# A change to a kernel

A Trainium2 kernel in raw Bass. Each change is traced through the code before it is run; then its result is given, and at the end why.

## The inputs

From the reference program:

~~~python
D_MODEL = 1024
BATCH = 1
SEQ = 2048
DEPTH = 2
N_MIXERS = 2
N_GLA = (DEPTH + 1) // 2
N_POOL = DEPTH // 2
GLA_HEADS = 4
GLA_KD = D_MODEL // 2
GLA_VD = D_MODEL
GLA_DK = GLA_KD // GLA_HEADS
GLA_DV = GLA_VD // GLA_HEADS
GLA_GATE_RANK = 16
GLA_GATE_NORMALIZER = 16.0
GLA_CHUNK = 64
GLA_IN = 2 * GLA_KD + 2 * GLA_VD + GLA_GATE_RANK
POOL_EXPAND = 2
POOL_WIDTH = POOL_EXPAND * D_MODEL
POOL_WINDOWS = (2, 4, 8, 16)
POOL_GROUPS = len(POOL_WINDOWS)
POOL_GW = POOL_WIDTH // POOL_GROUPS
DEEPNORM_ALPHA = (2.0 * DEPTH) ** 0.25
DEEPNORM_BETA = (8.0 * DEPTH) ** -0.25
LN_EPS = 1e-5
RMS_EPS = 1e-6
kernel_name = "gla_pool_interleaved_deepnorm"
_drawn_inputs = setup_inputs
def setup_inputs(seed: int = 0) -> dict:
    key = jax.random.key(seed)
    ks = jax.random.split(key, 16)
    f32 = jnp.float32
    nrm = lambda k, s, sc: (jax.random.normal(k, s, f32) * sc)
    return {
        "x": jax.random.normal(ks[0], (BATCH, SEQ, D_MODEL), f32),
        "gla_w_in": nrm(ks[1], (N_GLA, D_MODEL, GLA_IN), D_MODEL ** -0.5),
        "gla_w_gk": nrm(ks[2], (N_GLA, GLA_GATE_RANK, GLA_KD), GLA_GATE_RANK ** -0.5),
        "gla_b_gk": nrm(ks[3], (N_GLA, GLA_KD), 0.02),
        "gla_norm_w": 1.0 + nrm(ks[4], (N_GLA, GLA_DV), 0.02),
        "gla_w_out": nrm(ks[5], (N_GLA, GLA_VD, D_MODEL), GLA_VD ** -0.5 * DEEPNORM_BETA),
        "pool_w_in": nrm(ks[6], (N_POOL, D_MODEL, 2 * POOL_WIDTH), D_MODEL ** -0.5),
        "pool_w_grp": nrm(ks[7], (N_POOL, POOL_GROUPS, POOL_GW, POOL_GW), POOL_GW ** -0.5),
        "pool_b_grp": nrm(ks[8], (N_POOL, POOL_GROUPS, POOL_GW), 0.02),
        "pool_scale": 1.0 + nrm(ks[9], (N_POOL, POOL_WIDTH), 0.02),
        "pool_w_out": nrm(ks[10], (N_POOL, POOL_WIDTH, D_MODEL), POOL_WIDTH ** -0.5 * DEEPNORM_BETA),
        "ln_g": 1.0 + nrm(ks[11], (DEPTH, D_MODEL), 0.02),
        "ln_b": nrm(ks[12], (DEPTH, D_MODEL), 0.02),
    }
def setup_inputs(seed=0):
    import zlib
    import numpy as np
    out = dict(_drawn_inputs(seed))
    spreads = {}
    factors = {'gla_b_gk': 8.0, 'gla_norm_w': 8.0, 'pool_b_grp': 8.0, 'pool_scale': 8.0}
    for name, (base, spread) in spreads.items():
        noise = np.random.default_rng([zlib.crc32(name.encode()), seed]).standard_normal(out[name].shape)
        drawn = base * np.exp(spread * noise) if base else spread * noise
        out[name] = __import__('jax').numpy.asarray(drawn.astype(out[name].dtype))
    for name, factor in factors.items():
        out[name] = (out[name] * factor).astype(out[name].dtype)
    return out
~~~

## The kernel

This version passes the check below. Parts that the changes do not touch are left out, as marked.

~~~python
import concourse.bass as bass
from concourse import mybir
from contextlib import ExitStack
F32 = mybir.dt.float32
F32R = mybir.dt.float32r
I32 = mybir.dt.int32
ALU = mybir.AluOpType
ACT = mybir.ActivationFunctionType
ds = bass.ds
P = 128
SEQ = 2048
D = 1024
KT = D // P
HEADS = 4
DK = 128
DV = 256
CHUNK = 64
GATE_RANK = 16
GATE_NORMALIZER = 16.0
NT = SEQ // P
BLK = 512
NB = SEQ // BLK
KD = HEADS * DK
VD = HEADS * DV
# ... lines 25 to 27 left out
GW = POOL_W // GROUPS
GT = GW // P
# ... lines 30 to 34 left out
SBUF_START, SBUF_END = 16512, 229344
PRODUCTS = 7
HALF_K = KT // 2
PREPARED = 2
ORDER = (1, 5, 6, 2, 7, 3, 4)
DMA = 16
SQUARE = 32
QUADS = P // SQUARE
class Program:
    ROWS = 2
    QKV_LOADS = 4
    KN_STORED = (2 * HEADS - 1) * 2 * QUADS + 2
    def __init__(self, nc, ctx, a):
        self.nc, self.at, self.a = nc, SBUF_START, a
        sems = lambda name, n: [ctx.enter_context(nc.semaphore(f"{name}{i}")) for i in range(n)]
        self.ps = ctx.enter_context(nc.psum_tensor("banks", [P, 8, BLK], F32))
        scratch = lambda name, shape: nc.dram_tensor(name, shape, F32).ap()
        self.w_fused = scratch("w_fused", [MT, P, KT, P])
        self.x_in = scratch("x_in", [2, 8, P, KT // 2, BLK])
# ... lines 54 to 61 left out
        self.ident = self.place("ident", [P, P])
# ... lines 63 to 79 left out
        self.out_hi_at, self.at = self.at, self.at + KT * D * 4
# ... lines 81 to 83 left out
        self.at = self.ln_at
        self.b_hi, self.b_lo, self.b_raw = {}, {}, {}
# ... lines 86 to 94 left out
        self.qkv0_end, self.at = self.at, self.qkv0_at
        self.in_raw0 = self.place("in_raw0", [P, 2 * KT, P])
        self.in_end = self.at
# ... lines 98 to 104 stand in the diff
        self.place_qkv(1)
# ... lines 106 to 113 left out
        self.w_end = self.at
        self.w_hi_done, self.w_lo_done, self.last_copied = (sems(n, 1)[0] for n in ("w_hi_done", "w_lo_done", "last_copied"))
# ... lines 116 to 119 left out
        self.rows_at = SBUF_END - 4 * D * 4
        self.at = self.rows_at
        self.rows = [self.place(f"rows{s}", [P, D]) for s in range(self.ROWS)]
        self.rows_loaded = sems("rows_loaded", self.ROWS)
        self.at = self.rows_at + 2 * D * 4
# ... lines 125 to 130 stand in the diff
        self.pair_loaded = sems("pair_loaded", 2)
    def place(self, name, shape, dtype=F32):
        size = 4
        for n in shape[1:]:
            size *= n
        t = self.nc.alloc_sbuf_tensor_at(name, shape, dtype, offset=self.at)
        self.at += (size + 31) // 32 * 32
        return t
    def place_qkv(self, s):
        self.q[s] = self.place(f"q{s}", [P, HEADS, 2 * P])
        for name, tiles in (("k2", self.k2), ("kn", self.kn)):
            tiles[s] = self.place(f"{name}{s}", [P, KD])
        self.v[s] = self.place(f"v{s}", [P, VD])
# ... lines 144 to 154 stand in the diff
            sp.dma_start(self.kn_tiles[first:first + HALF_K, :, cols].rearrange("t (b i) j -> i t b j", i=SQUARE),
                         src[a * SQUARE:(a + 1) * SQUARE, :].rearrange("i (t b j) -> i t b j", b=QUADS, j=SQUARE)
# ... lines 157 to 160 left out
        for dst, src in ((self.k2, self.k2_tiles), (self.kn, self.kn_tiles)):
# ... lines 162 to 168 left out
    def load_pair(self, sp, raw, m, s):
        z_src = self.a["pool_w_in"][0].rearrange("(k p) c -> p k c", p=P)
        sp.dma_start(raw[:, 0:KT, :], self.w_fused[m]).then_inc(self.pair_loaded[s], DMA)
        sp.dma_start(raw[:, KT:2 * KT, :], z_src[:, :, m * P + POOL_W:(m + 1) * P + POOL_W]
                     ).then_inc(self.pair_loaded[s], DMA)
    def load_out_rows(self, sp, n):
        src = self.a["gla_w_out"][0].rearrange("(k p) c -> p k c", p=P)
        sp.dma_start(self.out_raw[:, 2 * n:2 * n + 2, :], src[:, 2 * n:2 * n + 2, :]).then_inc(self.out_loaded[n], DMA)
    def load_norm(self, sp):
        for ln, src in ((self.ln_g, self.a["ln_g"]), (self.ln_b, self.a["ln_b"])):
            sp.dma_start(ln[:], src[0:1, :].to_broadcast([P, D])).then_inc(self.ln_loaded, DMA)
def split_product(nc, out, a_hi, a_lo, b_hi, b_lo, first, last):
    nc.tensor.matmul(out, a_hi, b_hi, start=first, stop=False, skip_group_check=True)
# ... lines 182 to 193 stand in the diff
    p.at = p.in_end
    w_in = [p.place(f"p_in{s}", [P, GW]) for s in range(IN)]
# ... lines 196 to 234 stand in the diff
        def constants(dve):
# ... lines 236 to 255 left out
        with nc.Block() as block:
            @block.sync
            def _(sp):
                def load_in(n):
                    if n >= IN:
# ... lines 261 to 285 stand in the diff
                            sp.wait_ge(g_lo, (g - 1) * GT + c + 1)
                        sp.dma_start(w_grp[:, c, :], src_grp[:, g, c, :]).then_inc(grp_loaded[c], DMA)
                def store(n):
                    sp.wait_ge(copied, n + 1)
                    store_fused(sp, n)
                load_in(0)
# ... lines 292 to 314 stand in the diff
                nc.gpsimd.memset(p.ident[:], 0.0).then_inc(pool_done, 1)
                pool.wait_ge(pool_done, 1)
                nc.gpsimd.affine_select(out=p.ident[:], in_=p.ident[:], compare_op=ALU.not_equal, fill=1.0,
                                        base=0, pattern=[[-1, P]], channel_multiplier=1).then_inc(pool_done, 1)
# ... lines 319 to 337 left out
                for k in range(HALF_K):
                    nc.gpsimd.tensor_tensor(t4[:, k, :], b21[:, k, :], t2[:, k, :], ALU.subtract).then_inc(b_summed, 1)
                r = p.in_raw0
# ... lines 341 to 347 stand in the diff
                nc.gpsimd.tensor_tensor(s2[:], s1[:], a11, ALU.subtract).then_inc(w_summed, 1)
                pool.wait_ge(w_summed, 3)
                nc.gpsimd.tensor_tensor(s4[:], a12, s2[:], ALU.subtract)
            @block.tensor
            def _(pe):
                def turn(n):
                    pe.wait_ge(in_loaded[n % IN], (n // IN + 1) * DMA)
                    if n >= 2:
                        pe.wait_ge(lo, n - 1)
                    for c in range(GT):
# ... lines 358 to 371 stand in the diff
                pe.wait_ge(pool_done, 2)
                warm(WARM[0])
                turn(0)
                warm(WARM[1])
# ... lines 376 to 383 stand in the diff
                        pe.wait_ge(copied, n - 1)
                    for c in range(GT):
# ... lines 386 to 393 left out
            def _(act):
# ... lines 395 to 404 left out
                for n in range(TILES):
# ... lines 406 to 412 left out
                    if n == 0:
                        for c in range(GT):
# ... lines 415 to 426 stand in the diff
                        nc.scalar.activation(p.b_hi[j][:, rows, :], p.b_raw[j][:, rows, :], ACT.Copy).then_inc(b_hi_done, 1)
                    if n in W_PARTS_AT:
                        o = W_PARTS_AT[n]
# ... lines 430 to 436 stand in the diff
                copy_out(TILES - 2)
            @block.vector
            def _(dve):
# ... lines 440 to 443 left out
                for n in range(TILES):
# ... lines 445 to 448 left out
                    if n == 0:
                        for c in range(GT):
                            grp_part(0, c)
                    if n == 1:
# ... lines 453 to 458 stand in the diff
                        nc.vector.tensor_tensor(p.w_lo[ORDER[o]][:], (p.in_raw0[:, 0:HALF_K, :], p.sums[0][:])[o],
                                                p.w_hi[ORDER[o]][:].bitcast(F32), ALU.subtract).then_inc(p.w_lo_done, 1)
                    if n >= FIRST_PART:
                        j, rows = part(n)
# ... lines 463 to 469 left out
def project(nc, p, a, last_copy, last_store):
    V_STEPS = NT // 2
    EPOCH = V_STEPS
    STEPS = 3 * EPOCH
# ... lines 474 to 476 left out
    HALF_CHUNKS = HALF // CHUNK
    POS = {j: n for n, j in enumerate(ORDER)}
    PAIR_ROWS = 2 * GATE_RANK
    RANK_ROWS = 3 * PAIR_ROWS
# ... lines 481 to 488 left out
    KN_STORES = 2 * QUADS
    GK_PART_AT = {0: (0, 3), 1: (2, 3), 2: (4, 3), 3: (5, 3)}
    SILU_AT = {0: (1, 4), 1: (2, 4), 2: (5, 2), 3: (8, 5)}
# ... lines 492 to 497 stand in the diff
    x_hi, x_lo, x_raw = p.b_hi, p.b_lo, p.b_raw
    p.at = p.in_end
    raws = [p.in_raw0, p.place("h_raw1", [P, 2 * KT, P])]
    s1, s2, s3, s4 = p.sums
    p.at = p.head_at
# ... lines 503 to 509 left out
    g_at = p.at = p.w_end
    g_main = p.place("h_g_main", [P, 4, BLK])
    u2 = p.place("h_u2", [P, BLK])
    rank_raw = p.place("h_rank_raw", [P, KT, GATE_RANK])
# ... lines 514 to 517 left out
    p.at = p.head_at
    rank_w = p.place("h_rank_w", [P, KT, RANK_ROWS], F32R)
    p.at = p.head_at
    v_out = [p.place(f"h_v_out{s}", [P, 2, D]) for s in range(2)]
    assert p.at == alt_at
# ... lines 523 to 531 stand in the diff
    kn_last = p.place("h_kn_last", [P, 2, BLK])
    p.g_main, p.kn_last = g_main, kn_last
    held = []
    def sem(name):
        held.append(nc.alloc_semaphore("h_" + name))
        return held[-1]
    pair_loaded, g_stored = p.in_loaded, p.g_stored
    q_stored, k_stored, kn_stored = p.q_stored, p.k_stored, p.kn_stored
    x_loaded = [sem(f"x_loaded{n}") for n in range(PRODUCTS)]
    v_stored = [sem(f"v_stored{s}") for s in range(2)]
# ... lines 542 to 557 stand in the diff
        return "v" if i < V_STEPS else UNITS[i % EPOCH][0]
# ... lines 559 to 567 left out
    def parts_to(i, n):
        return sum(not native(c, o) for c in range(i + 1) for o in range(PRODUCTS) if (c, o) <= (i, n))
# ... lines 570 to 572 left out
    def column(i, b):
        name, h = UNITS[i % EPOCH]
        return h * DK + b * KD if name == "qk" else 2 * KD + VD + h * DV + b * P
    def bank(i, j):
        return p.ps[:, i % 2 * 3 + {1: 0, 2: 0, 6: 1, 7: 1, 4: 1, 5: 2, 3: 2}[j], :]
    def weights(i, j):
        r = raws[i % 2]
        return {1: r[:, 0:HALF_K, :], 2: r[:, HALF_K:KT, :], 4: r[:, KT + HALF_K:2 * KT, :],
# ... lines 581 to 589 stand in the diff
            return x[:, k, :]
# ... lines 591 to 603 left out
    gk_ps = p.ps[:, 6:8, :].rearrange("p b t -> p (b t)")
# ... lines 605 to 611 left out
    with nc.Block() as block:
# ... lines 613 to 624 stand in the diff
                             ).then_inc(x_loaded[n], DMA)
            def load_gk(m):
                h = m % HEADS
                if m:
                    sp.wait_ge(gk_lo, m)
# ... lines 630 to 645 stand in the diff
                             ).then_inc(terms_stored, DMA)
# ... lines 647 to 654 left out
            def store(scratch, m, col, n, src, stored):
                first = (m // HEADS * 2 + n) * HALF_K
# ... lines 657 to 674 left out
            def load_columns():
                with nc.allow_non_contiguous_dma(reason="small parameter vectors as columns"):
                    for dst, src in ((p.b_gk, a["gla_b_gk"][0].rearrange("(h d) -> d h", d=P)),
                                     (p.norm_w, a["gla_norm_w"][0].rearrange("(j d) -> d j", d=P)),
# ... lines 679 to 693 stand in the diff
                    if n == -1 and 1 <= i <= V_STEPS:
                        store_v(i - 1, 1)
                    if n == -1 and i and i % EPOCH == 0:
                        load_x(e - 1, PRODUCTS - 1)
# ... lines 698 to 724 stand in the diff
                            store_x_terms(i + 1)
# ... lines 726 to 756 left out
        def _(pe):
# ... lines 758 to 827 left out
            def turn_keys():
# ... lines 829 to 831 left out
                for n in range(2):
                    for c in range(HALF_K):
# ... lines 834 to 852 stand in the diff
                        gate_rows(m)
# ... lines 854 to 856 left out
        def _(act):
# ... lines 858 to 865 left out
            def turn_hi(e, n):
# ... lines 867 to 869 left out
                nc.scalar.activation(x_hi[j][:], x_raw[j][:], ACT.Copy).then_inc(x_hi_done, 1)
            def gates_free(m):
# ... lines 872 to 878 stand in the diff
                else:
                    act.wait_ge(terms_stored, V_STEPS * DMA)
# ... lines 881 to 891 left out
            def copy_u2(i):
                act.wait_ge(product_mm, PRODUCTS * i + POS[6] + 1)
                if kind(i) == "v":
                    if i >= 2:
                        act.wait_ge(v_stored[i % 2], i // 2 * 2 * DMA)
# ... lines 897 to 903 stand in the diff
                    dst = g_main[:, 1, :]
# ... lines 905 to 926 left out
            def copy_c11(i):
                act.wait_ge(product_mm, PRODUCTS * i + POS[2] + 1)
                nc.scalar.activation(v_out[i % 2][:, 0, N1], bank(i, 2), ACT.Copy).then_inc(c11_copied, 1)
# ... lines 930 to 943 stand in the diff
                    act.wait_ge(q_stored, 2 * HEADS * half * DMA)
                for r in range(3):
                    nc.scalar.activation(rank_w[:, :, r * PAIR_ROWS:r * PAIR_ROWS + GATE_RANK], rank_raw[:], ACT.Copy
# ... lines 947 to 969 left out
            def exps(m):
                h, first = m % HEADS, m // HEADS * HALF_CHUNKS
# ... lines 972 to 1013 left out
            for i in range(STEPS):
                for n in range(-1, PRODUCTS - 1):
# ... lines 1016 to 1029 left out
                        hi_part(i + 1, n)
                    elif i:
# ... lines 1032 to 1041 stand in the diff
                        rank_parts(i // EPOCH - 1)
# ... lines 1043 to 1055 left out
        def _(pool):
            def sums_read(i, j):
                if native(i - 1, POS[j]):
                    pool.wait_ge(w_hi_done, PRODUCTS * (i - 1) + POS[j] + 1)
                else:
# ... lines 1061 to 1067 stand in the diff
                sums_read(i, 6)
                nc.gpsimd.tensor_tensor(s2[:], s1[:], a11, ALU.subtract).then_inc(w_summed, 1)
# ... lines 1070 to 1077 left out
        def _(dve):
            def lo_part(i, n):
                if i >= STEPS or native(i, n):
                    return
                j = ORDER[n]
                dve.wait_ge(w_hi_done, PRODUCTS * i + n + 1)
                nc.vector.tensor_tensor(w_lo[j][:], weights(i, j), w_hi[j][:].bitcast(F32), ALU.subtract
                                        ).then_inc(w_lo_done, 1)
# ... lines 1086 to 1100 left out
            def add_c12(i):
# ... lines 1102 to 1107 left out
                nc.vector.tensor_tensor(dst, bank(i, 3), dst, ALU.add).then_inc(c12_added, 1)
            def x_terms(i, part):
                r = raws[i % 2]
# ... lines 1111 to 1117 stand in the diff
                else:
                    dve.wait_ge(x_summed, 4 * i + 1)
                    nc.vector.tensor_tensor(t2, b22, t1, ALU.subtract).then_inc(x_summed, 1)
                    dve.wait_ge(x_summed, 4 * i + 3)
                    nc.vector.tensor_tensor(t4, b21, t2, ALU.subtract).then_inc(x_summed, 1)
            def rank_parts(half):
                for r in range(3):
                    dve.wait_ge(rank_hi, 3 * half + r + 1)
                    first = r * PAIR_ROWS
# ... lines 1127 to 1129 left out
            def rank_round(half):
                for n in range(2):
                    dve.wait_ge(rank_rounded, 2 * half + n + 1)
                    rows, cols = slice(2 * PAIR_ROWS, RANK_ROWS), slice(n * BLK, (n + 1) * BLK)
                    nc.vector.tensor_tensor(rank[rows, cols], p.ps[rows, 6 + n, :], rank[rows, cols].bitcast(F32),
                                            ALU.subtract).then_inc(rank_ready, 1)
            def gk_part(m):
                dve.wait_ge(gk_hi, m + 1)
                rows = slice(PAIR_ROWS, 2 * PAIR_ROWS)
# ... lines 1139 to 1193 left out
            def norm_of(m):
                g = gates(m)
                dve.wait_ge(silu, 3 * m + 3)
                dve.wait_ge(columns, 4 * DMA)
# ... lines 1198 to 1204 stand in the diff
            for i in range(STEPS):
                for n in range(-1, PRODUCTS - 1):
# ... lines 1207 to 1219 left out
                    if n >= 0:
                        lo_part(i + 1, n)
                    elif i:
# ... lines 1223 to 1228 stand in the diff
                        log_min(m)
# ... lines 1230 to 1241 left out
def attend_and_norm(nc, p, a, phase):
    ln_g, ln_b, raw, ln_loaded = p.ln_g, p.ln_b, p.out_raw, p.ln_loaded
    p.at = p.out_hi_at
# ... lines 1245 to 1247 left out
    q, k2, kn, v, in_loaded = p.q, p.k2, p.kn, p.v, p.qkv_loaded
# ... lines 1249 to 1257 left out
    p.at = square_at
    sum_hi, sum_lo = p.place("a_sum_hi", [P, KD], F32R), p.place("a_sum_lo", [P, KD], F32R)
    p.at = sum_at
# ... lines 1261 to 1263 left out
    p.at = p.qkv0_end
# ... lines 1265 to 1269 left out
    p.at = p.qkv_end
# ... lines 1271 to 1278 left out
    p.at = p.mix_raw_at
    v_hi0, v_lo0, v_hi1, v_lo1 = (p.place(f"a_v_{n}", [P, VD], F32R) for n in ("hi0", "lo0", "hi1", "lo1"))
    v_hi, v_lo = [v_hi0, v_hi1], [v_lo0, v_lo1]
    p.at = p.out_end
    stage_rows = [p.place("a_stage_rows0", [P, 2, 2 * P])]
    assert p.at <= p.mix_raw_at
    p.at = p.keep_at
    stage_rows.append(p.place("a_stage_rows1", [P, 2, 2 * P]))
    stage_a, stage_b, stage_t = p.stage_a, p.stage_b, p.stage_t
    sem = lambda name: phase.enter_context(nc.semaphore("a_" + name))
# ... lines 1289 to 1298 left out
        sem(n) for n in (
            "w_hi_done", "w_lo_done", "zeroed", "scored", "masked", "kv_mm", "states", "o_mm", "squared", "summed",
            "rms_mid", "rms_done", "o_read", "gated_done", "o_hi_done", "o_lo_done", "y_mm", "y_read", "stats_done",
            "moments_done", "rstd_done", "shifted", "normed", "out_done", "kv_hi_done",
            "kv_lo_done", "sum_hi_done", "sum_lo_done"))
# ... lines 1304 to 1310 left out
    STAGED = NT // 2
# ... lines 1312 to 1335 left out
        def load_x(t, s):
            sp.dma_start(x[s][:], a["x"][0][ds(t * P, P), :]).then_inc(x_loaded[s], DMA)
# ... lines 1338 to 1747 left out
def pool_mix_and_out(nc, p, a, out_dram, phase):
    HALF = SEQ // 2
    HT = HALF // P // 2
    MIX, OUT = 2 * MT, NT
    STEPS = MIX + OUT
# ... lines 1753 to 1760 left out
    TERMS = (5, 6, 7, 4)
# ... lines 1762 to 1768 left out
        at = p.at
        x_lo[j] = p.place(f"m_x_lo{j}", [P, HALF_K, BLK], F32R)
        p.at = at
# ... lines 1772 to 1774 left out
    p.at = p.mix_at
# ... lines 1776 to 1781 left out
    p.at = p.out_hi_at
# ... lines 1783 to 1791 left out
    p.at = p.scores_at
    raw = [p.pair_raw0, p.place("m_pair_raw1", [P, 2 * KT, P])]
# ... lines 1794 to 1796 left out
    p.at = p.kn_at
# ... lines 1798 to 1802 left out
    p.at = p.qkv0_end
# ... lines 1804 to 1813 left out
    p.at = shared_at
    first_raw = p.place("m_first_raw", [P, HALF_K, BLK])
    p.at = shared_at
    res = [p.place(f"m_res{s}", [P, 2, D]) for s in range(3)]
    assert p.at <= p.mix_raw_at
    p.at = p.rows_at
    res.append(p.place("m_res3", [P, 2, D]))
    rows, rows_loaded = p.rows, p.rows_loaded
    stage_a, stage_b, stage_t = p.stage_a, p.stage_b, p.stage_t
    p.at = p.rows_at
    out_rows = p.place("m_out_rows", [P, 2, D])
    out_terms = p.place("m_out_terms", [P, 4, BLK])
    p.at = p.rows_at
    ahead = [p.place(f"m_ahead{n}", [P, HALF_K, BLK]) for n in range(PRELOADED)]
    p.at = p.rows_at
    ln_g, ln_b = p.place("m_ln_g", [P, D]), p.place("m_ln_b", [P, D])
    sem = lambda name: phase.enter_context(nc.semaphore("m_" + name))
    stored, pair_loaded = p.mixed_stored, p.pair_loaded
# ... lines 1832 to 1835 left out
        sem(n) for n in (
            "w_summed", "w_hi_done", "w_lo_done", "product_mm", "seeded", "p5_copied", "u2_copied", "c11_copied", "u3_added",
            "c12_added", "silu_n1", "silu_n2", "chain", "padded", "pooled", "mixed", "stage_turned", "stage_copied",
            "stage_sum", "stage_stored", "x_hi_done", "x_lo_done", "out_added", "stats_done", "moments_done", "rstd_done",
            "normed_mid", "normed", "ln_loaded", "out_rows_loaded", "out_summed", "out_terms_stored"))
# ... lines 1841 to 1853 left out
    def parts_to(s, n):
        return sum(parted(c, o) for c in range(s + 1) for o in range(PRODUCTS) if (c, o) <= (s, n))
# ... lines 1856 to 1907 left out
        def load_pair(s):
            i = first_step(s)
            if i < MIX:
                p.load_pair(sp, raw[s % 2], TILES[i], s % 2)
                return
            first, cols = (KT, 0)[epoch(i) - 2], (i - MIX) % KT * 2 * P
            v = raw[s % 2][:].rearrange("p (k b) t -> p k (b t)", b=2)
            for half in range(2):
                k = half * HALF_K
                sp.dma_start(v[:, k:k + HALF_K, :],
                             p.mixed[first + k:first + k + HALF_K, :, cols:cols + 2 * P].rearrange("k p c -> p k c")
                             ).then_inc(pair_loaded[s % 2], DMA)
        def load_x(e, n):
            j = ORDER[n]
            dst = ahead[n] if n < PRELOADED else x_raw[j]
            if e <= 1:
                src = p.x_terms[e, j - 1]
            elif j in TERMS:
                src = p.w_terms[e - 2, :, TERMS.index(j), :, :]
            else:
                k, c = {1: (0, 0), 2: (HALF_K, 0), 3: (HALF_K, BLK)}[j]
                k += (KT, 0)[e - 2]
                src = out_src[:, k:k + HALF_K, c:c + BLK]
            sp.dma_start(dst[:], src).then_inc(x_loaded[n], DMA)
# ... lines 1932 to 2298 left out
        def lo_part(s, n):
            if not parted(s, n):
                return
            j = ORDER[n]
            dve.wait_ge(w_hi_done, parts_to(s, n))
            nc.vector.tensor_tensor(w_lo[j][:], weights(s, j), w_hi[j][:].bitcast(F32), ALU.subtract
                                    ).then_inc(w_lo_done, 1)
# ... lines 2306 to 2541 left out
~~~

## The check

Each version is built for the chip and then run in the instruction-level simulator with its race detector on. The run must end, and the outputs must be finite and agree with the reference within bounds. A version can fail by a data race, a semaphore race, a deadlock, NaN or inf, wrong values, a read of memory that it has not written, or a refusal by the build. The simulator fills memory that was never written with NaN and refuses most reads of bytes that still belong to an earlier tile. The race detector takes semaphore waits and drains, with what follows from them, as order. Queue order serves between TensorE's matmuls and transposes, except in the row-tile case below; on another engine it does not order a compute instruction's write after an earlier compute instruction's read, whatever the distance. It also counts as data races, when nothing orders them, two engines on one PSUM bank and 32-partition quadrant, reads included; two matmuls from different row tiles of one tiling mode into one bank and quadrant; and two Pool instructions in which different Q7 cores both read or both write the same 16 partitions, the cores being counted from each operand's start partition. A wait on an engine's compute instruction covers its earlier compute instructions. Most reads of SBUF or PSUM bytes last written under another tensor's name are refused, padding included.

## Change 1, to the kernel above

~~~diff
--- before.py
+++ after.py
@@ -98,7 +98,8 @@
         self.at = self.in_end + 2 * KT * P * 4
         self.sums = [self.place(f"h_s{n}", [P, HALF_K, P]) for n in range(1, 5)]
         self.in_loaded = sems("in_loaded", 2)
-        self.x_in_stored = sems("x_in_stored", 2)
+        self.x_turned, self.x_stored = sems("x_turned", 1)[0], sems("x_stored", 1)[0]
+        self.x_rows_loaded = sems("x_rows_loaded", 2)
         self.q_stored, self.k_stored, self.kn_stored = (sems(n, 1)[0] for n in ("q_stored", "k_stored", "kn_stored"))
         self.head_at = self.in_end + 2 * KT * P * 4 + 4 * HALF_K * P * 4
         self.qkv1_at = self.at = self.head_at + self.qkv0_end - self.qkv0_at
@@ -125,6 +126,8 @@
         self.stage_a, self.stage_b = (self.place(f"m_stage_{n}", [P, 2, 2, P]) for n in "ab")
         self.stage_t = self.place("m_stage_t", [P, 4, 2, P])
         assert self.at <= SBUF_END
+        self.at = self.w_end
+        self.x_rows = [self.place(f"x_rows{b}", [P, D]) for b in range(2)]
         self.mix_raw_at = self.rows_at - 2 * KT * P * 4
         self.at = self.mix_raw_at
         self.pair_raw0 = self.place("pair_raw0", [P, 2 * KT, P])
@@ -144,11 +147,25 @@
         self.at += HEADS * P * 2
     def x_tile(self, n):
         return n // KT * KT + n % KT // 2 + n % 2 * HALF_K
-    def load_x_pair(self, sp, raw, i):
-        for b in range(2):
-            sp.dma_start(raw[:, b * KT:(b + 1) * KT, :].rearrange("p (q k) t -> p q (k t)", q=2),
-                         self.x_in[i // HALF_K, 2 * b:2 * b + 2, :, i % HALF_K, :].rearrange("q p n -> p q n")
-                         ).then_inc(self.in_loaded[i % 2], DMA)
+    def load_x_rows(self, sp, u):
+        t = self.x_tile(u)
+        src = self.a["x"][0][t * P:(t + 1) * P, :].rearrange("(b i) c -> i b c", i=SQUARE)
+        for g in range(QUADS):
+            sp.dma_start(self.x_rows[u % 2][g * SQUARE:(g + 1) * SQUARE, :].rearrange("i (b c) -> i b c", b=QUADS),
+                         src[:, :, g * D // QUADS:(g + 1) * D // QUADS]).then_inc(self.x_rows_loaded[u % 2], DMA)
+    def turn_x(self, dve, u, raw):
+        dve.wait_ge(self.x_rows_loaded[u % 2], (u // 2 + 1) * QUADS * DMA)
+        out = raw[:, u % 2 * KT:(u % 2 + 1) * KT, :].rearrange("p k (b i) -> p b k i", i=SQUARE)
+        self.nc.vector.transpose(out, self.x_rows[u % 2][:].rearrange("p (b k j) -> p b k j", b=QUADS, j=SQUARE)
+                                 ).then_inc(self.x_turned, 1)
+    def store_x(self, sp, u, raw):
+        sp.wait_ge(self.x_turned, u + 1)
+        half, c, b = u // KT, u % KT // 2, u % 2
+        sp.dma_start(self.x_in[half, 2 * b:2 * b + 2, :, c, :].rearrange("q p n -> p q n"),
+                     raw[:, b * KT:(b + 1) * KT, :].rearrange("p (q k) t -> p q (k t)", q=2)
+                     ).then_inc(self.x_stored, DMA)
+    def by_rows(self, w):
+        return w.rearrange("(g k j) c -> g j k c", g=QUADS, j=SQUARE)
     def store_turned_keys(self, sp, first, head, src):
         for a in range(QUADS):
             cols = slice(head * P + a * SQUARE, head * P + (a + 1) * SQUARE)
@@ -182,12 +199,13 @@
     nc.tensor.matmul(out, a_hi, b_lo, start=False, stop=False, skip_group_check=True)
     return nc.tensor.matmul(out, a_lo, b_hi, start=False, stop=last, skip_group_check=True)
 def prepare(nc, p, a):
-    IN, ROWS = 4, 2
+    IN = 4
     V_LOADS = {1: (0, 0), 7: (0, BLK), 3: (HALF_K, BLK), 2: (HALF_K, 0)}
     V_FIRST = 3
     V_PARTS = {1: 4, 7: 8, 5: 12, 3: 12, 6: 16, 2: 16, 4: 16}
     FIRST_PART = 18
-    PAIR_AT = 23
+    TURNS_AT = {16: 0, 17: 1}
+    ROWS_AT = {9: 0, 10: 1, 18: 2, 19: 3}
     W_PARTS_AT = {30: 0, 31: 1}
     WARM = (5, 4)
     OUT_LAG = 2
@@ -196,39 +214,33 @@
     assert p.at == p.in_end + 2 * KT * P * 4
     w_grp = p.place("p_grp", [P, GT, GW])
     out = [p.place(f"p_out{s}", [P, GW]) for s in range(2)]
-    x_out = [p.place(f"p_x{s}", [P, KT, P]) for s in range(2)]
-    rows = [p.place(f"p_rows{s}", [P, D]) for s in range(ROWS)]
+    t_hi = [p.place(f"p_t_hi{s}", [P, GT, P], F32R) for s in range(2)]
+    t_lo = [p.place(f"p_t_lo{s}", [P, GT, P], F32R) for s in range(2)]
+    p.at = p.in_end + 9 * KT * P * 4
     grp_hi, grp_lo = [], []
     for s in range(2):
         grp_hi.append(p.place(f"p_grp_hi{s}", [P, GT, GW], F32R))
         grp_lo.append(p.place(f"p_grp_lo{s}", [P, GT, GW], F32R))
-    t_hi = [p.place(f"p_t_hi{s}", [P, GT, P], F32R) for s in range(2)]
-    t_lo = [p.place(f"p_t_lo{s}", [P, GT, P], F32R) for s in range(2)]
-    assert p.at <= SBUF_END
+    assert p.at <= p.w_end
     with ExitStack():
         held = []
         def sem(name):
             held.append(nc.alloc_semaphore("p_" + name))
             return held[-1]
         in_loaded = [sem(f"in_loaded{s}") for s in range(IN)]
-        rows_loaded = [sem(f"rows_loaded{s}") for s in range(ROWS)]
         stored = p.fused_stored
         grp_loaded = [sem(f"grp_loaded{c}") for c in range(GT)]
         b_loaded = {j: sem(f"b_loaded{j}") for j in V_LOADS}
-        (g_hi, g_lo, turned, hi, lo, multiplied, copied, x_turned, x_copied, pool_done, ones_in, w_summed,
+        (g_hi, g_lo, turned, hi, lo, multiplied, copied, pool_done, ones_in, w_summed,
          b_summed, b_hi_done) = (
-            sem(n) for n in ("g_hi", "g_lo", "turned", "hi", "lo", "multiplied", "copied", "x_turned", "x_copied",
-                             "pool_done", "ones_in", "w_summed", "b_summed", "b_hi_done"))
+            sem(n) for n in ("g_hi", "g_lo", "turned", "hi", "lo", "multiplied", "copied", "pool_done", "ones_in", "w_summed", "b_summed", "b_hi_done"))
         src_in = a["pool_w_in"][0].rearrange("(k p) c -> k p c", p=P)
-        v_src = a["gla_w_in"][0].rearrange("(k p) c -> p k c", p=P)
+        v_src = p.by_rows(a["gla_w_in"][0])
         src_grp = a["pool_w_grp"][0].rearrange("g (k p) c -> p g k c", p=P)
         turned_ps = [p.ps[:, s, :] for s in range(2)]
         out_ps = [p.ps[:, 2 + s, :] for s in range(2)]
-        x_ps = [p.ps[:, 4 + 2 * s:6 + 2 * s, :].rearrange("p b (k t) -> p (b k) t", t=P) for s in range(2)]
         TILES = GROUPS * KT
         SPLIT_AT = 2
-        def x_tile(n):
-            return n // 4 if n % 4 == 1 else None
         def part(n):
             o, first = (n - FIRST_PART) // 2, (n - FIRST_PART) % 2 * 2
             return tuple(V_PARTS)[o], slice(first, first + 2)
@@ -261,25 +273,10 @@
                         sp.wait_ge(turned, n - IN + 1)
                     sp.dma_start(w_in[n % IN][:], src_in[n % KT, :, n // KT * GW:(n // KT + 1) * GW]
                                  ).then_inc(in_loaded[n % IN], DMA)
-                def load_x(t):
-                    if t >= ROWS:
-                        sp.wait_ge(x_turned, t - ROWS + 1)
-                    first = p.x_tile(t) * P
-                    sp.dma_start(rows[t % ROWS][:], a["x"][0][first:first + P, :]).then_inc(rows_loaded[t % ROWS], DMA)
-                def store_x(t):
-                    sp.wait_ge(x_copied, t + 1)
-                    half, c, b = t // KT, t % KT // 2, t % 2
-                    sp.dma_start(p.x_in[half, 2 * b:2 * b + 2, :, c, :].rearrange("q p n -> p q n"),
-                                 x_out[t % 2][:].rearrange("p (q k) t -> p q (k t)", q=2)
-                                 ).then_inc(p.x_in_stored[t % 2], DMA)
                 def load_values(j, n):
                     k, c = V_LOADS[j]
-                    sp.dma_start(p.b_raw[j][:, n, :], v_src[:, k + n, 2 * KD + c:2 * KD + c + BLK]
+                    sp.dma_start(p.b_raw[j][:, n, :], v_src[:, :, k + n, 2 * KD + c:2 * KD + c + BLK]
                                  ).then_inc(b_loaded[j], DMA)
-                def load_first_pair():
-                    for s in range(2):
-                        sp.wait_ge(p.x_in_stored[s], DMA)
-                    p.load_x_pair(sp, p.in_raw0, 0)
                 def load_grp(g):
                     for c in range(GT):
                         if g:
@@ -292,23 +289,20 @@
                 load_grp(0)
                 for n in range(1, IN - 1):
                     load_in(n)
-                load_x(0)
                 for n in range(TILES):
                     if n + IN - 1 < TILES:
                         load_in(n + IN - 1)
-                    if x_tile(n) is not None and x_tile(n) + 1 < KT:
-                        load_x(x_tile(n) + 1)
                     if n >= 2:
                         store(n - 2)
-                    if x_tile(n) is not None and x_tile(n) >= 1:
-                        store_x(x_tile(n) - 1)
+                    if n in ROWS_AT:
+                        u = ROWS_AT[n]
+                        if u >= 2:
+                            p.store_x(sp, u - 2, p.in_raw0)
+                        p.load_x_rows(sp, u)
                     if 0 <= n - V_FIRST < len(V_LOADS) * HALF_K:
                         load_values(tuple(V_LOADS)[(n - V_FIRST) // HALF_K], (n - V_FIRST) % HALF_K)
-                    if n == PAIR_AT:
-                        load_first_pair()
                     if n % KT == 0 and n // KT + 1 < GROUPS:
                         load_grp(n // KT + 1)
-                store_x(KT - 1)
                 store(TILES - 2)
             @block.gpsimd
             def _(pool):
@@ -341,7 +335,7 @@
                 s1, s2, s3, s4 = p.sums
                 a11, a12, a21, a22 = (r[:, q * HALF_K:(q + 1) * HALF_K, :] for q in range(4))
                 pool.wait_ge(g_lo, GROUPS * GT)
-                pool.wait_ge(p.in_loaded[0], 2 * DMA)
+                pool.wait_ge(p.x_turned, 2)
                 nc.gpsimd.tensor_tensor(s1[:], a21, a22, ALU.add).then_inc(w_summed, 1)
                 nc.gpsimd.tensor_tensor(s3[:], a11, a21, ALU.subtract).then_inc(w_summed, 1)
                 pool.wait_ge(w_summed, 1)
@@ -358,14 +352,6 @@
                         last = nc.tensor.transpose(turned_ps[n % 2][:, c * P:(c + 1) * P],
                                                    w_in[n % IN][:, c * P:(c + 1) * P], p.ident[:])
                     last.then_inc(turned, 1)
-                def turn_x(t):
-                    pe.wait_ge(rows_loaded[t % ROWS], (t // ROWS + 1) * DMA)
-                    if t >= 2:
-                        pe.wait_ge(x_copied, t - 1)
-                    for k in range(KT):
-                        last = nc.tensor.transpose(x_ps[t % 2][:, k, :], rows[t % ROWS][:, k * P:(k + 1) * P],
-                                                   p.ident[:])
-                    last.then_inc(x_turned, 1)
                 def warm(count):
                     for _ in range(count):
                         nc.tensor.matmul(out_ps[1][:, 0:P], p.ident[:], p.ident[:], start=True, stop=True)
@@ -376,8 +362,6 @@
                 for n in range(TILES):
                     if 0 < n < TILES - 1:
                         turn(n + 1)
-                    if x_tile(n) is not None:
-                        turn_x(x_tile(n))
                     g = n // KT
                     pe.wait_ge(lo, n + 1)
                     if n >= 2:
@@ -415,12 +399,6 @@
                             grp_part(0, c)
                     elif 0 <= n % KT - SPLIT_AT < GT and n // KT + 1 < GROUPS:
                         grp_part(n // KT + 1, n % KT - SPLIT_AT)
-                    if x_tile(n) is not None:
-                        t = x_tile(n)
-                        act.wait_ge(x_turned, t + 1)
-                        if t >= 2:
-                            act.wait_ge(p.x_in_stored[t % 2], t // 2 * DMA)
-                        nc.scalar.activation(x_out[t % 2][:], x_ps[t % 2], ACT.Copy).then_inc(x_copied, 1)
                     if n >= FIRST_PART:
                         j, rows = part(n)
                         act.wait_ge(b_summed, V_PARTS[j])
@@ -430,7 +408,7 @@
                         if o:
                             act.wait_ge(w_summed, 1)
                         else:
-                            act.wait_ge(p.in_loaded[0], 2 * DMA)
+                            act.wait_ge(p.x_turned, 1)
                         act.wait_ge(multiplied, (GROUPS - 1) * KT)
                         nc.scalar.activation(p.w_hi[ORDER[o]][:], (p.in_raw0[:, 0:HALF_K, :], p.sums[0][:])[o], ACT.Copy
                                              ).then_inc(p.w_hi_done, 1)
@@ -453,6 +431,8 @@
                         constants(dve)
                     if 0 <= n % KT - SPLIT_AT < GT and n // KT + 1 < GROUPS:
                         grp_part(n // KT + 1, n % KT - SPLIT_AT)
+                    if n in TURNS_AT:
+                        p.turn_x(dve, TURNS_AT[n], p.in_raw0)
                     if n in W_PARTS_AT:
                         o = W_PARTS_AT[n]
                         dve.wait_ge(p.w_hi_done, o + 1)
@@ -492,6 +472,7 @@
     NORM_AT = {0: (2, -1), 1: (3, 1), 2: (6, 2), 3: (9, -1)}
     LATE_P5 = (STEP_OF["qk", 1], STEP_OF["qk", 3])
     LAST = 2 * HEADS - 1
+    X_AT = (1, 3)
     NATIVE = (5, 6)
     TURN_HI = {0: (0, 3), 1: (0, 4), 2: (0, 5), 3: (1, -1), 4: (1, 0), 5: (1, 3), 6: (1, 5)}
     TURN_LO = {0: (0, 4), 1: (0, 5), 2: (1, -1), 3: (1, 0), 4: (1, 1), 5: (1, 5), 6: (2, 1)}
@@ -523,9 +504,6 @@
     g_alt = p.place("h_g_alt", [P, 4, BLK])
     p.at = alt_at
     terms = p.place("h_terms", [P, 4, BLK])
-    p.at = g_at
-    rows = p.place("h_rows", [P, D])
-    x_out = p.place("h_x_out", [P, KT, P])
     p.at = p.qkv_end
     k2_last = p.place("h_k2_last", [P, 2, BLK])
     p.at += 4 * HALF_K * P * 2
@@ -542,16 +520,16 @@
     k_done = [sem(f"k_done{n}") for n in range(2)]
     w_hi_done, w_lo_done = p.w_hi_done, p.w_lo_done
     (columns, w_summed, x_hi_done, x_lo_done, product_mm, seeded, p5_copied, u2_copied, c11_copied, c21_copied,
-     u3_added, c12_added, rows_loaded, x_turned, x_copied, x_stored, x_summed, terms_stored, rank_loaded, rank_hi, rank_lo, rank_mm,
+     u3_added, c12_added, x_summed, terms_stored, rank_loaded, rank_hi, rank_lo, rank_mm,
      rank_rounded, rank_ready, gk_loaded, gk_hi, gk_lo, gk_mm, ln_done, chain, scanned, ends_read, q_exp, exps_ready, q_done,
      turned, kn_copied, kn_turned, silu, normed) = (
         sem(n) for n in (
             "columns", "w_summed", "x_hi_done", "x_lo_done", "product_mm", "seeded", "p5_copied",
-            "u2_copied", "c11_copied", "c21_copied", "u3_added", "c12_added", "rows_loaded", "x_turned", "x_copied", "x_stored", "x_summed", "terms_stored",
+            "u2_copied", "c11_copied", "c21_copied", "u3_added", "c12_added", "x_summed", "terms_stored",
             "rank_loaded", "rank_hi", "rank_lo", "rank_mm", "rank_rounded", "rank_ready", "gk_loaded", "gk_hi", "gk_lo",
             "gk_mm", "ln_done", "chain", "scanned", "ends_read", "q_exp", "exps_ready", "q_done", "turned", "kn_copied",
             "kn_turned", "silu", "normed"))
-    w_src = a["gla_w_in"][0].rearrange("(k p) c -> p k c", p=P)
+    w_src = p.by_rows(a["gla_w_in"][0])
     N1, N2 = slice(0, BLK), slice(BLK, HALF)
     MAIN, ALT = 0, 1
     def kind(i):
@@ -581,9 +559,13 @@
                 5: s1[:], 6: s2[:], 7: s3[:], 3: s4[:]}[j]
     def second_row(i):
         return raws[i % 2][:, KT:KT + HALF_K, :]
+    def pair_ready(i):
+        if i < V_STEPS:
+            return p.x_turned, 2 * i + 2
+        return pair_loaded[i % 2], ((i - V_STEPS) // 2 + 1) * 2 * QUADS * DMA
     def weights_ready(i, j):
         if j in (1, 2, 4) or i == 0:
-            return pair_loaded[i % 2], 2 * (i // 2 + 1) * DMA
+            return pair_ready(i)
         return w_summed, 4 * (i - 1) + {5: 1, 6: 2, 7: 3, 3: 4}[j]
     def moving(i, x, k):
         if i < V_STEPS:
@@ -613,12 +595,10 @@
         @block.sync
         def _(sp):
             def load_pair(i):
-                if i < V_STEPS:
-                    p.load_x_pair(sp, raws[i % 2], i)
-                    return
                 for b in range(2):
-                    sp.dma_start(raws[i % 2][:, b * KT:(b + 1) * KT, :], w_src[:, :, column(i, b):column(i, b) + P]
-                                 ).then_inc(pair_loaded[i % 2], DMA)
+                    for g in range(QUADS):
+                        sp.dma_start(raws[i % 2][g * SQUARE:(g + 1) * SQUARE, b * KT:(b + 1) * KT, :],
+                                     w_src[g, :, :, column(i, b):column(i, b) + P]).then_inc(pair_loaded[i % 2], DMA)
             def load_x(e, n):
                 sp.wait_ge(product_mm, 7 * (e * EPOCH - 1) + n + 1)
                 sp.dma_start(x_raw[ORDER[n]][:], p.x_in[e - 1, (0, 1, 3, 7, 4, 5, 6)[ORDER[n] - 1]]
@@ -630,16 +610,6 @@
                 for r in range(RANK_ROWS // GATE_RANK):
                     sp.dma_start(w_gk_raw[r * GATE_RANK:(r + 1) * GATE_RANK, :],
                                  a["gla_w_gk"][0][:, h * DK:(h + 1) * DK]).then_inc(gk_loaded, DMA)
-            def load_rows(u):
-                if u > KT:
-                    sp.wait_ge(x_turned, u - KT)
-                first = p.x_tile(u) * P
-                sp.dma_start(rows[:], a["x"][0][first:first + P, :]).then_inc(rows_loaded, DMA)
-            def store_x(u):
-                sp.wait_ge(x_copied, u - KT + 1)
-                half, c, b = u // KT, u % KT // 2, u % 2
-                sp.dma_start(p.x_in[half, 2 * b:2 * b + 2, :, c, :].rearrange("q p n -> p q n"),
-                             x_out[:].rearrange("p (q k) t -> p q (k t)", q=2)).then_inc(x_stored, DMA)
             def store_x_terms(i):
                 sp.wait_ge(x_summed, 4 * (i + 1))
                 sp.dma_start(p.x_in[i // HALF_K, 4:8, :, i % HALF_K, :].rearrange("q p n -> p q n"), terms[:]
@@ -679,15 +649,15 @@
                                      (p.b_grp, a["pool_b_grp"][0].rearrange("g (m d) -> d (g m)", d=P)),
                                      (p.scale, a["pool_scale"][0].rearrange("(m d) -> d m", d=P))):
                         sp.dma_start(dst[:], src).then_inc(columns, DMA)
-            load_rows(KT)
             last_store(sp)
-            for s in range(2):
-                sp.wait_ge(p.x_in_stored[s], NT // 4 * DMA)
-            load_pair(1)
             load_gk(0)
             with nc.allow_non_contiguous_dma(reason="16 columns of the gates' first factor"):
-                sp.dma_start(rank_raw[:], w_src[:, :, 2 * KD + 2 * VD:2 * KD + 2 * VD + GATE_RANK]
-                             ).then_inc(rank_loaded, DMA)
+                for g in range(QUADS):
+                    sp.dma_start(rank_raw[g * SQUARE:(g + 1) * SQUARE, :, :],
+                                 w_src[g, :, :, 2 * KD + 2 * VD:2 * KD + 2 * VD + GATE_RANK]).then_inc(rank_loaded, DMA)
+            for u in (2, 3):
+                p.store_x(sp, u, raws[1])
+                p.load_x_rows(sp, u + 2)
             for i in range(STEPS):
                 e = i // EPOCH + 1
                 for n in range(-1, PRODUCTS - 1):
@@ -698,27 +668,24 @@
                     if n >= 0 and i % EPOCH == EPOCH - 1 and i + 1 < STEPS:
                         if n == 0:
                             sp.wait_ge(terms_stored, HALF_K * e * DMA)
+                            sp.wait_ge(p.x_stored, KT * e * DMA)
                         load_x(e, n)
-                    if n == 0 and i + 2 < STEPS:
+                    if n == 0 and V_STEPS <= i + 2 < STEPS:
                         sp.wait_ge(w_lo_done, parts_to(i, PRODUCTS - 1))
                         sp.wait_ge(w_hi_done, PRODUCTS * (i + 1))
                         if i:
                             sp.wait_ge(w_summed, 4 * i)
                         if i < V_STEPS:
                             sp.wait_ge(x_summed, 4 * (i + 1))
-                        if HALF_K <= i + 2 < V_STEPS:
-                            sp.wait_ge(x_stored, 2 * (i + 3 - HALF_K) * DMA)
+                            sp.wait_ge(p.x_stored, 2 * (i + 1) * DMA)
                         load_pair(i + 2)
                     if i == 0 and n == 0:
                         store_x_terms(0)
-                    if i < HALF_K and n in (2, 5):
-                        u = KT + 2 * i + n // 5
-                        if u + 1 < NT:
-                            load_rows(u + 1)
-                        if n == 2:
-                            store_x(u)
-                    if 1 <= i <= HALF_K and n == -1:
-                        store_x(KT + 2 * i - 1)
+                    if i + 2 < V_STEPS and n in X_AT:
+                        u = 2 * (i + 2) + X_AT.index(n)
+                        p.store_x(sp, u, raws[i % 2])
+                        if u + 2 < NT:
+                            p.load_x_rows(sp, u + 2)
                     if i < V_STEPS and n == 5:
                         store_v(i, 0)
                         if i + 1 < V_STEPS:
@@ -834,19 +801,9 @@
                         last = nc.tensor.transpose(p.ps[:, 6 + n, c * P:(c + 1) * P], k2_of(m)[:, n, c * P:(c + 1) * P],
                                                    p.ident[:])
                     last.then_inc(turned, 1)
-            def turn_x(u):
-                pe.wait_ge(rows_loaded, (u - KT + 1) * DMA)
-                if u > KT:
-                    pe.wait_ge(x_copied, u - KT)
-                for k in range(KT):
-                    last = nc.tensor.transpose(p.ps[:, 6 + k // HALF_K, k % HALF_K * P:(k % HALF_K + 1) * P],
-                                               rows[:, k * P:(k + 1) * P], p.ident[:])
-                last.then_inc(x_turned, 1)
             for i in range(STEPS):
                 for n in range(PRODUCTS):
                     product(i, n)
-                    if i < HALF_K and n in (2, 5):
-                        turn_x(KT + 2 * i + n // 5)
                     if (i, n) == (STEPS - 1, PRODUCTS - 1):
                         turn_keys()
                     for m in due(GATE_AT, i, n):
@@ -872,7 +829,7 @@
                 if m % HEADS:
                     act.wait_ge(g_stored[MAIN], gate_stores(m, MAIN))
                     if m < HEADS:
-                        act.wait_ge(x_stored, KT * DMA)
+                        act.wait_ge(p.x_turned, NT)
                 elif m:
                     act.wait_ge(k_stored, 2 * m * DMA)
                     act.wait_ge(kn_stored, KN_STORES * m * DMA)
@@ -897,7 +854,6 @@
                     elif i == 0:
                         for s in range(2):
                             act.wait_ge(p.fused_stored[s], GROUPS * KT // 2 * DMA)
-                            act.wait_ge(p.x_in_stored[s], NT // 4 * DMA)
                     dst = v_out[i % 2][:, 0, N2]
                 elif kind(i) == "g" and unit(i) % HEADS:
                     gates_free(unit(i))
@@ -930,14 +886,9 @@
             def copy_c21(i):
                 act.wait_ge(product_mm, PRODUCTS * i + POS[4] + 1)
                 nc.scalar.activation(v_out[i % 2][:, 1, N1], bank(i, 4), ACT.Copy).then_inc(c21_copied, 1)
-            def copy_x(u):
-                act.wait_ge(x_turned, u - KT + 1)
-                if u > KT:
-                    act.wait_ge(x_stored, (u - KT) * DMA)
-                nc.scalar.activation(x_out[:].rearrange("p k t -> p (k t)"), gk_ps, ACT.Copy).then_inc(x_copied, 1)
             def rank_parts(half):
                 if half == 0:
-                    act.wait_ge(rank_loaded, DMA)
+                    act.wait_ge(rank_loaded, QUADS * DMA)
                     for s in range(2):
                         act.wait_ge(v_stored[s], V_STEPS * DMA)
                 else:
@@ -1032,10 +983,6 @@
                         hi_part(i, PRODUCTS - 1)
                     for turn in turning(TURN_HI, i, n):
                         turn_hi(*turn)
-                    if i < HALF_K and n == 3:
-                        copy_x(KT + 2 * i)
-                    if 1 <= i <= HALF_K and n == -1:
-                        copy_x(KT + 2 * i - 1)
                     for m in due(GK_PART_AT, i, n):
                         gk_part(m)
                     if i >= V_STEPS and i % EPOCH == 0 and n == 4:
@@ -1061,7 +1008,7 @@
                     pool.wait_ge(w_lo_done, parts_to(i - 1, POS[j]))
             def weight_sums(i):
                 a11, a12, a21, a22 = weights(i, 1), weights(i, 2), second_row(i), weights(i, 4)
-                pool.wait_ge(pair_loaded[i % 2], 2 * (i // 2 + 1) * DMA)
+                pool.wait_ge(*pair_ready(i))
                 sums_read(i, 5)
                 nc.gpsimd.tensor_tensor(s1[:], a21, a22, ALU.add).then_inc(w_summed, 1)
                 pool.wait_ge(w_summed, 4 * (i - 1) + 1)
@@ -1111,7 +1058,7 @@
                 b11, b21, b12, b22 = (r[:, q * HALF_K:(q + 1) * HALF_K, :].rearrange("p k t -> p (k t)") for q in range(4))
                 t1, t2, t3, t4 = (terms[:, n, :] for n in range(4))
                 if part == 0:
-                    dve.wait_ge(pair_loaded[i % 2], 2 * (i // 2 + 1) * DMA)
+                    dve.wait_ge(*pair_ready(i))
                     dve.wait_ge(terms_stored, i * DMA)
                     nc.vector.tensor_tensor(t1, b12, b11, ALU.subtract).then_inc(x_summed, 1)
                     nc.vector.tensor_tensor(t3, b22, b12, ALU.subtract).then_inc(x_summed, 1)
@@ -1198,7 +1145,21 @@
                 for j in range(2):
                     nc.vector.tensor_scalar(g[:, 2 * j:2 * j + 2, :], g[:, 2 * j:2 * j + 2, :], p.norm_w[:, j:j + 1], None,
                                             ALU.mult).then_inc(normed, 1)
-            for n in range(PREPARED, PRODUCTS):
+            def turn_x(i, b):
+                o = i - 2
+                if o >= 0:
+                    dve.wait_ge(w_hi_done, PRODUCTS * (o + 1))
+                    dve.wait_ge(w_lo_done, parts_to(o, PRODUCTS - 1))
+                    dve.wait_ge(x_summed, 4 * (o + 1))
+                    dve.wait_ge(p.x_stored, 2 * (o + 1) * DMA)
+                    if o:
+                        dve.wait_ge(w_summed, 4 * o)
+                p.turn_x(dve, 2 * i + b, raws[i % 2])
+            turn_x(1, 0)
+            for n in range(PREPARED, HALF_K):
+                lo_part(0, n)
+            turn_x(1, 1)
+            for n in range(HALF_K, PRODUCTS):
                 lo_part(0, n)
             x_terms(0, 0)
             x_terms(0, 1)
@@ -1223,6 +1184,8 @@
                         lo_part(i, PRODUCTS - 1)
                     if n in (4, 5) and i + 1 < V_STEPS:
                         x_terms(i + 1, n - 4)
+                    if n in X_AT and i + 2 < V_STEPS:
+                        turn_x(i + 2, X_AT.index(n))
                     if i >= V_STEPS and i % EPOCH == 0 and n == 4:
                         rank_parts(i // EPOCH - 1)
                     for m in due(LN_AT, i, n):
~~~

### Trace

1. Hunks in order.
 - `Program`: `x_in_stored[2]` becomes single semaphores `x_turned` and `x_stored`, plus `x_rows_loaded[2]`.
 - `x_rows[2]`, 4 KiB each, is placed at `w_end`.
 - New helpers `load_x_rows`, `turn_x` (DVE transpose), `store_x` and `by_rows`.
 - `prepare` layout: PE x buffers go, and `t_hi`/`t_lo` move below `grp_hi`.
 - `prepare` sp: `ROWS_AT` drives row loads and stores; values load through `by_rows`. Pool, ACT and DVE wait on `x_turned` or turn x; PE turns are removed.
 - `project`: `h_rows`, `h_x_out` and their semaphores go; `pair_ready` is new; `load_pair` is split in four; stores and turns happen at `X_AT`; gates wait on `x_turned`.

2. Is the contraction order consistent? `load_x_rows` puts x row b*32+i, column g*256+c at partition g*32+i, free (b, c), with c=(k j). Each 32x32 block turn gives `raw[g*32+j, k, b*32+i]`, channel g*256+k*32+j. `by_rows` uses `"(g k j) c -> g j k c"`, so weight partition g*32+j, slot k is the same channel. Values, q/k/g weights and `rank_raw` all use it. Consistent. The Trainium skill's vector page says a DVE transpose works on 32x32 blocks, SBUF to SBUF, which is how it is used.

3. Does the `load_values` operand fit? The source is [4, 32, 512] and the destination [128, 512]. Both name 65536 elements in the same order, with the DRAM side carrying the extra dimension. No printed line shows whether the builder demands equal ranks, so this stays a small risk. One DMA per part keeps the `b_loaded` counts.

4. Layout in `prepare`, offsets from `in_end`: `w_in` 0 to 8192, `w_grp` to 16384, `p_out` to 20480, `t_hi` to 24576, `t_lo` to 28672. `grp_hi` starts at 9*4096=36864, where the removed `x_out` and `rows` also left it, and the groups end at 69632. One qkv set is 13312 bytes, so `qkv1` starts at 16384+13312=29696 and ends at 43008. The remaining placements before `w_end` are left out. Seven pairs of 2 KiB `w_hi`/`w_lo` would end at 71680, above 69632.

5. Do `v_out` writes (16384 to 32768) hit live `t_hi`/`t_lo`? `copy_u2(0)` waits `product_mm` and both `fused_stored` at `GROUPS * KT // 2 * DMA`. A completed PE product covers the earlier PE reads of `t_hi` and `t_lo`. Dropping the `x_in_stored` wait goes with the removed buffer.

6. `x_rows` over `h_g_main`, both 8 KiB at `w_end`: the main gates wait `p.x_turned, NT`, so all 16 row reads are complete. Each turn waited for its loads, so no load is left either. Closed.

7. Row slots: the load of u+2 into `x_rows[u % 2]` follows `store_x(u)`, whose `sp.wait_ge(self.x_turned, u + 1)` shows the slot was read. Loads post 4*16=64 and the turn waits `(u // 2 + 1) * QUADS * DMA`: 64 for u=0, 256 for u=6, 512 for u=14. The next load on that slot's semaphore cannot be issued before the wait passed, so only its own four DMAs can complete the count.

8. First pair: DVE turns 0 and 1 at n=16, 17. ACT part 0 reads `in_raw0[:, 0:HALF_K, :]`, inside tile 0, so `x_turned` 1 is enough; Pool waits for 2. DVE's low part waits `w_hi_done`, posted after ACT's wait. `turn_x(1, 0)` then writes `h_raw1` over `w_in`; PE's reads of `w_in` precede the turned tiles that feed the last split. The lines of that split are left out.

9. Can turns and stores wait in a circle? Turn 4 needs row load 4, issued after `store_x(2)`, which needs only turn 2. Turn 2 needs row load 3's predecessor at n=18, which needs turn 0. Turn 6 at step 1 needs `w_hi_done` 14 and `w_summed` 4, both from work before or at the start of step 1. No cycle appears.

10. Now `x_stored`. One semaphore is raised by all sixteen stores: `.then_inc(self.x_stored, DMA)`. Readers of the counts are `dve.wait_ge(p.x_stored, 2 * (o + 1) * DMA)` in `turn_x`, and sp before `load_pair` and `load_x`. Can stores beyond those meant be in flight at a wait?
 First trip, i=2, o=0: DVE waits for 32, meaning stores 0 and 1 have finished reading `raws[0]`. sp issued store 0 at n=18 and store 1 at n=19. At the start of `project`, `for u in (2, 3): p.store_x(sp, u, raws[1])` issues stores 2 and 3 after only `x_turned` 3 and 4. Turns 2 and 3 have o=-1 and never wait on `x_stored`.

11. So four stores, 64 increments in total, may be in flight when DVE waits for 32. Does anything order 0 and 1 before 2 and 3? sp waits `x_turned` between them, plus `last_store`, which concerns the fused stores. The block boundary does not help visibly: the old code waited for `x_in_stored` again in `project`. The DMA page of the Trainium skill says completion is not FIFO per issuing engine, and that two DMAs in flight sharing a semaphore can fill one another's count, asking for one semaphore per in-flight slot. Increments of stores 0 and 2 can therefore meet 32 with store 1 still reading `in_raw0`.

12. Middle trip, i=5, o=3: the wait is 128 for stores 0 to 7. Turns 8 and 9 are already done, and stores 8 and 9 were issued at step 2, n=1 and 3, so up to 160 increments are possible. Last trip, i=7, o=5: the wait is 192 while stores 12 and 13 can be out. sp's wait of 224 at step 6 also has stores 14 and 15, issued at step 5, behind it. The same flaw at every trip.

13. Was the old single `x_stored` alike? There `copy_x(u)` waited `(u - KT) * DMA` before refilling the only `x_out`, so one store was in flight at a time. `p.x_in_stored` had one semaphore per slot. The new pair of raw buffers loses that serialisation.

14. Consequence for data: after an early pass, `turn_x(2, 0)` and `turn_x(2, 1)` overwrite `raws[0]`, which store 0 or 1 may still read. That is a write after read resting on the ambiguous count; the ambiguous wait itself is met first.

15. Weighing: layout, row slots, gate reuse and progress close. The value load's rank mismatch is only possible. The `x_stored` count is wrong on every schedule in the sense that unordered increments can satisfy `turn_x(2, 0)`'s wait of 32. The forecast is a semaphore race there, with a data race on `raws[0]` as its second face.

Verdict before the run: it fails with a semaphore race (chance of passing: 12 in 100).

### Result

The version passed the check. It also gave the right result on a Trainium2 chip.

## Why change 1 passed

A near version failed with a data race:

~~~text
RaceCondition: Single-core race (core 0)
READ(x_rows1_127) without proper synchronization with prior op WRITE(h_w_gk_raw_1516) that updates h_gk_loaded to 16, but this READ only waited on h_gk_loaded >= 0. The prior op is SDMA packets on HWDGE queue of SP (qSPDynamicHW) engines 0,1,2,3,4,5,6,7,8,9,10,11,12,13,14,15 (#114 on engine 0).
Prior Instruction I-1531 :  SP DMACopy out=[dt.float32@h_w_gk_raw_1516_set:[[128, 16], [1, 128]]] in=[dt.float32@in_gla_w_gk_set:[[512, 16], [1, 128]]] queue=qSPDynamicHW mode=Copy oob_is_err=True cce_op=AluOpType.bypass single_packet=False ant_dge_precooked=True  update:S[h_gk_loaded]+=16
[cut]
~~~

From that version to this one:

~~~diff
--- before.py
+++ after.py
@@ -127,5 +127,5 @@
         self.stage_t = self.place("m_stage_t", [P, 4, 2, P])
         assert self.at <= SBUF_END
-        self.at = self.rows_at + 2 * D * 4
+        self.at = self.w_end
         self.x_rows = [self.place(f"x_rows{b}", [P, D]) for b in range(2)]
         self.mix_raw_at = self.rows_at - 2 * KT * P * 4
@@ -222,5 +222,5 @@
         grp_hi.append(p.place(f"p_grp_hi{s}", [P, GT, GW], F32R))
         grp_lo.append(p.place(f"p_grp_lo{s}", [P, GT, GW], F32R))
-    assert p.at <= p.rows_at + 2 * D * 4
+    assert p.at <= p.w_end
     with ExitStack():
         held = []
~~~

The easiest place to break is `turn_x(2, 0)`, which overwrites `raws[0]` behind a count of `x_stored` that store 2 may also be raising. The count 32 does not stand alone there. `p.turn_x` also waits on `x_rows_loaded`, and the load of rows 4 is issued after stores 0, 1 and 2 (`p.store_x(sp, u, raws[1])`, then `p.load_x_rows(sp, u + 2)`).

These stores (128 partitions) and row loads (32) all divide by 16, so by the Trainium skill's DMA page each uses all 16 engines. An engine's semaphore increment lands only after its earlier writes. The full 192 for rows 4 therefore implies that stores 0, 1 and 2 have landed.

Generally, turn 2i waits for a load issued after store 2i-2, which covers stores 2i-4 and 2i-3, the ones that read that buffer.

The near version shows the other risk. With `x_rows` at `self.rows_at + 2 * D * 4`, the message names a read of `x_rows1` against the write of `h_w_gk_raw` by `load_gk(0)`, with nothing waited on `h_gk_loaded`. The only reader of `x_rows` is `turn_x`, a DVE turn; which turn it was is cut from the message. `self.at = self.w_end` puts the 8192 bytes under `h_g_main`, also 8192 bytes, whose first writers `copy_p5` and `copy_u2` wait, through `gates_free`, for `p.x_turned, NT`.

The trace in hindsight. Step 11 went wrong: "Increments of stores 0 and 2 can therefore meet 32 with store 1 still reading `in_raw0`." The count alone may indeed be ambiguous by the DMA page, but the step assumed it was the only order before the overwrite. Step 9 had already written that turn 4 needs row load 4, issued after `store_x(2)`. Together with `dve.wait_ge(self.x_rows_loaded[u % 2], (u // 2 + 1) * QUADS * DMA)`, that orders stores 0 and 1. The step's "four stores, 64 increments in total, may be in flight" is false too: store 3 waits for turn 3, whose row load 3 was issued after store 1, so stores 0 and 1 have landed before store 3 is issued.

Steps 12, 14 and 15 repeat the error. Turn 10 waits for load 10, issued after store 8, and needs stores 6 and 7. Before `load_pair(8)`, sp's own `x_turned` wait for store 15 implies load 15, issued after store 13. Step 13 is true as written, since two stores may now be in flight, but the row loads still give the order that each overwrite up to `load_pair(8)` needs; before `load_pair(9)` sp waits for 256, the total of all sixteen stores.

Step 9's phrase "row load 3's predecessor" means row load 2. How the checker judges the shared count itself is not printed. Step 6 rightly closed the `x_rows` placement.

To carry over. When several DMAs in flight share a semaphore, look at every wait before the overwrite: a full count from a later 16-engine DMA of the same queue covers that queue's earlier writes on all those engines. When scratch is moved, check each tile that shares its new bytes for a wait on the scratch's last read.
